# A change to a kernel

A Trainium2 kernel in Tile for eight cores. Each change is traced through the code before it is run; then its result is given, and at the end why.

## The inputs

From the reference program:

~~~python
D_MODEL = 1024
BATCH = 1
SEQ = 1024
DEPTH = 1
RMS_EPS = 1e-6
SSD_D_INNER = 2 * D_MODEL
SSD_HEADDIM = 64
SSD_N_HEADS = SSD_D_INNER // SSD_HEADDIM
SSD_N_GROUPS = 4
SSD_D_STATE = 128
SSD_CONV = 4
SSD_CHUNK = 128
SSD_CONV_DIM = SSD_D_INNER + 2 * SSD_N_GROUPS * SSD_D_STATE
MLSTM_N_HEADS = 4
MLSTM_D_V = 2 * D_MODEL
MLSTM_D_QK = D_MODEL
MLSTM_HEAD_V = MLSTM_D_V // MLSTM_N_HEADS
MLSTM_HEAD_QK = MLSTM_D_QK // MLSTM_N_HEADS
MLSTM_CONV = 4
MLSTM_CHUNK = 128
D_FF = -(-(8 * D_MODEL) // (3 * 256)) * 256
IN_SPLITS = (SSD_D_INNER,
             SSD_CONV_DIM,
             SSD_N_HEADS,
             2 * MLSTM_D_QK,
             MLSTM_D_V,
             MLSTM_D_V,
             2 * MLSTM_N_HEADS,
             2 * D_MODEL)
D_IN_PROJ = sum(IN_SPLITS)
kernel_name = "hybrid_ssd_mlstm_gated_adaln_block"
_first_inputs = setup_float32
_narrow_inputs = setup_float32
~~~

## The kernel

This version passes the check below. Parts that the changes do not touch are left out, as marked.

~~~python
import math
from contextlib import ExitStack
import concourse.bass as bass
import concourse.tile as tile
from concourse import mybir
from concourse.kernels.custom_comms import mesh
from concourse.replica_groups import get_cc_xor_peer_info
BF = mybir.dt.bfloat16
F32 = mybir.dt.float32
ALU = mybir.AluOpType
AF = mybir.ActivationFunctionType
ALL = [list(range(8))]
EPS = 1e-6
N1, N2, N3, N4 = 6, 40, 40, 26
ARENA = 184 * 1024
dt_bytes = {BF: 2, F32: 4}
LN16 = math.log(16.0)
C_Z, C_XS, C_B, C_C, C_DT = 0, 2048, 4096, 4608, 5120
C_Q, C_K, C_V, C_O, C_IF, C_G = 5152, 6176, 7200, 9248, 11296, 11304
def input_shard_spec():
    return {}
def kernel(tc, ins, outs):
    nc = tc.nc
    V, S, P, T = nc.vector, nc.scalar, nc.gpsimd, nc.tensor
    ds = bass.ds
    es = ExitStack()
    E = mybir.EngineType
    ENG = {E.PE, E.Activation, E.DVE, E.Pool}
    def route(arm, rank):
        info = get_cc_xor_peer_info(arm.logical, (arm.logical % 8) ^ rank, node_id_4=arm.node_id_4)
        return dict(pid=info.peer_pid, routing_id=info.peer_routing_id, dma_engine_mask=info.peer_dma_mask)
    def engines_between(arm, src, dst):
        base = arm.logical - arm.logical % 8
        info = get_cc_xor_peer_info(base + src, src ^ dst, node_id_4=arm.node_id_4)
        return bin(info.peer_dma_mask).count("1")
# ... lines 36 to 39 left out
    const = es.enter_context(tc.sbuf_pool(name="const", bufs=1))
# ... lines 41 to 46 left out
    held = {}
    def place(size, top=False):
        spans = sorted(held.values())
        edges = [(0, 0)] + spans + [(ARENA, ARENA)]
        holes = [(a[1], b[0]) for a, b in zip(edges, edges[1:]) if b[0] - a[1] >= size]
        if not holes:
            return None
        return holes[-1][1] - size if top else holes[0][0]
    def at(name, shape, dt, top=False):
        n = dt_bytes[dt]
        for d in shape[1:]:
            n *= d
        n = -(-n // 32) * 32
        off = held.pop("=" + name)[0] if "=" + name in held else place(n, top)
        assert off is not None, (name, n, sorted((v, k) for k, v in held.items()))
        held[name] = (off, off + n)
        return arena.tile(list(shape), dt, name=name, offset=off)
    def reserve(*sizes):
        for name, n in sizes:
            n = -(-n // 32) * 32
            off = place(n)
            held["=" + name] = (off, off + n)
    def rel(*names):
        for name in names:
            del held[name]
    def mm(shape=(128, 512), dt=F32, name="mm"):
        return pp.tile(list(shape), dt, name="mm", tag="mm")
    def sm(shape=(128, 512), dt=F32):
        return psm.tile(list(shape), dt, name="sm", tag="sm")
    def trp(shape=(128, 8, 128), dt=BF):
        return ptr.tile(list(shape), dt, name="tr", tag="tr")
    w_in = ins["w_in"][0].rearrange("(k p) c -> p k c", p=128)
    w_ada = ins["w_ada"][0].rearrange("(k p) c -> p k c", p=128)
    crow8 = const.tile([8, 128], BF, name="crow8")
    nc.sync.dma_start(out=crow8[:], in_=ins["c"][0].rearrange("(k p) -> k p", p=128))
    wada1 = at("wada1", [128, 8, 256], BF)
    nc.sync.dma_start(out=wada1[:], in_=w_ada[:, :, ds(pid * 256, 256)])
    bada = at("bada", [1, 768], BF)
    nc.sync.dma_start(out=bada[:, 0:256], in_=ins["b_ada"][:, ds(pid * 256, 256)])
    x_sb = at("x_sb", [128, 8, 1024], BF)
    xv = ins["x"][0].rearrange("(c p) d -> p c d", p=128)
    for c in range(0, 8, 2):
        nc.sync.dma_start(out=x_sb[:, c:c + 2, :], in_=xv[:, c:c + 2, :])
    for name, n in (("sqa", 2048), ("sqv", 2048), ("dgx", 2048), ("mrow1", 1024), ("mall1", 1024)):
        reserve((name, n))
    reserve(("hT0", 8192), ("gma0", 4096), ("vext0", 2056), ("vw0", 2056), ("hT1", 8192), ("wzo", 8192), ("wg", 4096),
            ("gma1", 4096), ("vext1", 2056), ("vw1", 2056), ("dtm", 2048), ("pair", 12288), ("xsT", 4096),
            ("raw6", 192), ("sp5", 160), ("l5", 160), ("cum", 320), ("dec", 128), ("expA", 128), ("expT", 128),
            ("fnrow", 2048), ("nrow", 256), ("mall2", 2048), ("gb", 1024), ("bg", 32), ("u", 32), ("mc", 32), ("mend", 36),
            ("wst", 32), ("spc", 32), ("emt", 32), ("lft", 32), ("z8", 32), ("ab", 160))
    identf = const.tile([128, 128], F32, name="identf")
    P.memset(identf[:], 0.0)
    P.affine_select(out=identf[:], in_=identf[:], pattern=[[-1, 128]], compare_op=ALU.not_equal, fill=1.0, base=0, channel_multiplier=1)
    ident = const.tile([128, 128], BF, name="ident")
    V.tensor_copy(ident[:], identf[:])
    nhalf = const.tile([128, 8], F32, name="nhalf")
    P.memset(nhalf[:], -0.5)
    onesf = const.tile([128, 128], F32, name="onesf")
    P.memset(onesf[:], 1.0)
    ones = const.tile([128, 128], BF, name="ones")
    P.memset(ones[:], 1.0)
    triuf = const.tile([128, 128], F32, name="triuf")
    P.affine_select(out=triuf[:], in_=onesf[:], pattern=[[1, 128]], compare_op=ALU.is_ge, fill=0.0, base=0, channel_multiplier=-1)
    triu = const.tile([128, 128], BF, name="triu")
    V.tensor_copy(triu[:], triuf[:])
    strict = const.tile([128, 128], BF, name="strict")
    P.affine_select(out=strict[:], in_=onesf[:], pattern=[[-1, 128]], compare_op=ALU.is_ge, fill=0.0, base=-1, channel_multiplier=1)
    nl16 = const.tile([128, 1], F32, name="nl16")
    P.memset(nl16[:], -LN16)
    cps = trp((128, 8))
    T.transpose(cps[:], crow8[:], ident[0:8, 0:8])
    cact = const.tile([128, 8], BF, name="cact")
    S.activation(cact[:], cps[:], AF.Silu)
    m1 = sm((1, 256))
    for k in range(8):
        T.matmul(m1[:], lhsT=cact[:, k:k + 1], rhs=wada1[:, k, :], start=k == 0, stop=k == 7)
    mrow1 = at("mrow1", [1, 256], F32)
    V.tensor_add(mrow1[:], m1[:], bada[:, 0:256])
    mall1 = at("mall1", [8, 256], F32)
    mesh.tile_mesh_allgather_device(tc, mall1[:], mrow1[:], "R p f -> S (R p) f", replica_groups=ALL)
    gate = const.tile([1, 4], F32, name="gate")
    nc.sync.dma_start(out=gate[0:1, 0:1], in_=mrow1[0:1, 0:1])
    def load_w(name, segs, n):
        t = at(name, [128, 8, n], BF)
        o = 0
        for off, w in segs:
            nc.sync.dma_start(out=t[:, :, o:o + w], in_=w_in[:, :, ds(off, w)])
            o += w
        return t
    hd = pid // 2
    par = pid % 2
    wv6 = load_w("wv6", [(C_V + pid * 256, 256), (C_DT + pid * 4, 4), (C_IF + 4 + hd, 1), (C_IF + hd, 1)], 262)
    prow = const.tile([1, 16], BF, name="prow")
    nc.sync.dma_start(out=prow[:, 0:4], in_=ins["ssd_dt_bias"][:, ds(pid * 4, 4)])
    nc.sync.dma_start(out=prow[:, 4:5], in_=ins["mlstm_if_bias"][:, ds(4 + hd, 1)])
    nc.sync.dma_start(out=prow[:, 5:6], in_=ins["mlstm_if_bias"][:, ds(hd, 1)])
    nc.sync.dma_start(out=prow[:, 6:10], in_=ins["ssd_a_log"][:, ds(pid * 4, 4)])
    drow = const.tile([1, 4], BF, name="drow")
    nc.sync.dma_start(out=drow[:], in_=ins["ssd_d"][:, ds(pid * 4, 4)])
    wbc = load_w("wbc", [(C_B + par * 512 + hd * 128, 128)], 128)
    cw = at("cw", [5, 5, 128], BF)
# ... lines 148 to 159 left out
    fnrow = at("fnrow", [1, 1024], BF)
    nc.sync.dma_start(out=fnrow[:], in_=ins["final_norm_w"][:].unsqueeze(0))
    nrow = at("nrow", [32, 128], BF)
# ... lines 163 to 166 left out
    ssx = const.tile([128, 8], F32, name="ssx")
    rsx = const.tile([128, 8], F32, name="rsx")
# ... lines 169 to 171 left out
    def stats(c, on_dve):
        if on_dve:
            V.scalar_tensor_tensor(sqv[:], x_sb[:, c, :], 1.0, x_sb[:, c, :], op0=ALU.mult, op1=ALU.mult, accum_out=ssx[:, c:c + 1])
        else:
            S.activation(sqa[:], x_sb[:, c, :], AF.Square, accum_out=ssx[:, c:c + 1])
    def rstd_x(hf):
        hs = slice(4 * hf, 4 * hf + 4)
        V.tensor_scalar(rsx[:, hs], ssx[:, hs], 1.0 / 1024, EPS, op0=ALU.mult, op1=ALU.add)
        P.tensor_tensor(rsx[:, hs], rsx[:, hs], nhalf[:, 0:4], op=ALU.pow)
    def diag_x(hf):
        for c in range(4 * hf, 4 * hf + 4):
            V.tensor_scalar(dgx[:, c, :], ident[:], rsx[:, c:c + 1], None, op0=ALU.mult)
    hT = [at("hT%d" % hf, [128, 8, 512], BF) for hf in range(2)]
    def x_t(hf, k):
        tp = mm((128, 4, 128)) if k % 2 else trp((128, 4, 128), F32)
        for j in range(4):
            T.matmul(tp[:, j, :], lhsT=x_sb[:, 4 * hf + j, k * 128:(k + 1) * 128], rhs=dgx[:, 4 * hf + j, :], start=True, stop=True)
        return tp[:].rearrange("p c t -> p (c t)")
    def x_evac(hf, k, tpf, on_dve):
        dst = hT[hf][:, k, :]
        if on_dve:
            V.tensor_scalar(dst, tpf, sc1[:, k:k + 1], sh1[:, k:k + 1], op0=ALU.mult, op1=ALU.add)
        else:
            S.activation(dst, tpf, AF.Identity, scale=sc1[:, k:k + 1], bias=sh1[:, k:k + 1])
# ... lines 196 to 202 left out
    sh1 = const.tile([128, 8], F32, name="sh1")
    V.tensor_copy(sh1[:].rearrange("p (r j) -> p j r", j=2), mps[:, :, 0:4])
    sc1 = const.tile([128, 8], F32, name="sc1")
# ... lines 206 to 220 left out
    par = const.tile([128, 16], F32, name="par")
# ... lines 222 to 224 left out
    dcol = const.tile([128, 4], F32, name="dcol")
# ... lines 226 to 240 left out
    wtiles = []
    done = [0]
    def pump(cap):
        while len(wtiles) < len(plan) and len(wtiles) - done[0] < cap:
            i = len(wtiles)
            src, a, b = plan[i]
            if place(a * b * 2, True) is None:
                return
            t = at("w%d" % i, [128, a, b], BF, True)
            nc.sync.dma_start(out=t[:], in_=src)
            wtiles.append(t)
    def used(n=1, cap=N4):
        for _ in range(n):
            rel("w%d" % done[0])
            done[0] += 1
        pump(cap)
# ... lines 257 to 262 left out
        ps = mm()
# ... lines 264 to 275 left out
    cwc = const.tile([128, 5, 6], F32, name="cwc")
# ... lines 277 to 280 left out
    nwc = const.tile([128, 32], F32, name="nwc")
    diagd = const.tile([128, 2, 128], BF, name="diagd")
    def conv_params():
        cwp = trp((128, 5, 6))
        for b in range(5):
            T.transpose(cwp[:, b, 0:5], cw[:, b, :], ident[0:5, 0:5])
        V.tensor_copy(cwc[:, :, 0:5], cwp[:, :, 0:5])
        for (_, _, ci, _) in blocks:
            P.affine_select(out=dgc[:, ci], in_=cwc[:, ci, 0:4].unsqueeze(2).broadcast_to([128, 4, 128]),
                            pattern=[[0, 4], [1, 128]], compare_op=ALU.is_equal, fill=0.0, base=0, channel_multiplier=-1)
        P.affine_select(out=diagd[:].rearrange("p b (j e) -> p (b j) e", e=64), in_=dcol[:].unsqueeze(2).broadcast_to([128, 4, 64]),
                        pattern=[[0, 2], [64, 2], [1, 64]], compare_op=ALU.is_equal, fill=0.0, base=0, channel_multiplier=-1)
    def proj_block(i, halves=(0, 1)):
        wt, bi, ci, dst = blocks[i]
        pre = pres[i]
        for hf in halves:
            ps = mm()
            for k in range(8):
                T.matmul(ps[:], lhsT=wt[:, k, bi * 128:(bi + 1) * 128], rhs=hT[hf][:, k, :], start=k == 0, stop=k == 7)
            V.tensor_copy(pre[:, 4 + hf * 512:4 + (hf + 1) * 512], ps[:])
    def conv_dve(i):
        wt, bi, ci, dst = blocks[i]
        pre = pres[i]
        acc = at("acc%d" % i, [128, 1024], BF)
        tmp = at("tmp%d" % i, [128, 1024], BF)
        V.tensor_scalar(acc[:], pre[:, 4:1028], cwc[:, ci, 3:4], cwc[:, ci, 4:5], op0=ALU.mult, op1=ALU.add)
        V.tensor_scalar(tmp[:], pre[:, 2:1026], cwc[:, ci, 1:2], None, op0=ALU.mult)
        V.tensor_add(acc[:], acc[:], tmp[:])
        V.scalar_tensor_tensor(acc[:], pre[:, 3:1027], cwc[:, ci, 2:3], acc[:], op0=ALU.mult, op1=ALU.add)
        V.scalar_tensor_tensor(acc[:], pre[:, 1:1025], cwc[:, ci, 0:1], acc[:], op0=ALU.mult, op1=ALU.add)
        return lambda: S.activation(dst, acc[:], AF.Silu)
    def conv_block(i):
        wt, bi, ci, dst = blocks[i]
        pre = pres[i]
        for hf in range(2):
            ps = trp((128, 512), F32)
            for s in range(4):
                T.matmul(ps[:], lhsT=dgc[:, ci, s, :], rhs=pre[:, 1 + s + hf * 512:513 + s + hf * 512], start=s == 0, stop=s == 3)
            S.activation(dst[:, hf * 512:(hf + 1) * 512], ps[:], AF.Silu, bias=cwc[:, ci, 4:5])
    A = TOT = None
    coef = const.tile([128, 5], F32, name="coef")
# ... lines 322 to 326 left out
    A, TOT = cum[:, 0], cum[:, 1]
# ... lines 328 to 346 left out
    def gs1():
        S.activation(coef[:, 0:4], par[:, 6:10], AF.Exp)
        V.tensor_scalar(coef[:, 0:4], coef[:, 0:4], -1.0, None, op0=ALU.mult)
        t5 = raw6[:, :, 0:5]
        V.tensor_scalar(raw6[:, :, 4:5], raw6[:, :, 4:5], -1.0, None, op0=ALU.mult)
        V.scalar_tensor_tensor(ab[:], t5, -1.0, t5, op0=ALU.mult, op1=ALU.max)
        S.activation(ab[:], ab[:], AF.Exp, scale=-1.0)
        S.activation(ab[:], ab[:], AF.Ln, bias=1.0)
        V.scalar_tensor_tensor(sp5[:], t5, 0.0, ab[:], op0=ALU.max, op1=ALU.add)
        V.tensor_tensor(l5[:], sp5[:], coef[:].unsqueeze(1).broadcast_to([128, 8, 5]), op=ALU.mult)
# ... lines 357 to 372 left out
    def gs_dr():
        for c in range(8):
            P.affine_select(out=gma[c // 4][:, c % 4], in_=l5[:, c, 0:4].unsqueeze(2).broadcast_to([128, 4, 128]),
                            pattern=[[0, 4], [1, 128]], compare_op=ALU.is_ge, fill=0.0, base=0, channel_multiplier=-1)
    def gs_dm(cs):
        for c in cs:
            gmf = gma[c // 4][:, c % 4].rearrange("p h l -> p (h l)")
            dm = sm()
            T.matmul(dm[:], lhsT=strict[:], rhs=gmf, start=True, stop=True)
            S.activation(gmf, dm[:], AF.Exp)
    def gs3():
        for hf in range(2):
            up = sm((1, 512))
            for j in range(4):
                T.transpose(up[:, j * 128:(j + 1) * 128], u[:, hf * 4 + j:hf * 4 + j + 1], identf[:])
            V.tensor_tensor_scan(mrow[:, hf * 512:(hf + 1) * 512], up[:], z8[0:1, 0:1].broadcast_to([1, 512]),
                                 0.0 if hf == 0 else mrow[:, 511:512], op0=ALU.max, op1=ALU.max)
    def gs4():
        for hf in range(2):
            mb = sm((128, 4, 128))
            T.matmul(mb[:].rearrange("p a b -> p (a b)"), lhsT=onesf[0:1, :], rhs=mrow[:, hf * 512:(hf + 1) * 512], start=True, stop=True)
            V.tensor_copy(mend[:, 1 + hf * 4:5 + hf * 4], mb[:, :, 127])
            dtf = at("dtf%d" % hf, [128, 4, 128], F32)
            V.tensor_tensor(dtf[:], mb[:], u[:, hf * 4:hf * 4 + 4].unsqueeze(2).broadcast_to([128, 4, 128]), op=ALU.subtract)
            P.affine_select(out=dtf[:], in_=dtf[:], pattern=[[0, 4], [1, 128]], compare_op=ALU.is_ge, fill=1e30, base=0, channel_multiplier=-1)
            for j in range(4):
                c = hf * 4 + j
                S.activation(wib[:, c, :], mb[:, j, :], AF.Exp, scale=-1.0, bias=mend[:, c:c + 1])
            S.activation(dtm[:, hf * 4:hf * 4 + 4, :], dtf[:], AF.Exp, scale=-1.0, bias=nl16[:])
        V.tensor_sub(wst[:], u[:], mend[:, 1:9])
        S.activation(wst[:], wst[:], AF.Exp, bias=nl16[:])
        V.tensor_sub(spc[:], mend[:, 0:8], mend[:, 1:9])
        S.activation(spc[:], spc[:], AF.Exp)
    def gs5():
        mcp = sm((128, 8))
        for c in range(8):
            T.transpose(mcp[:, c:c + 1], mrow[:, c * 128:(c + 1) * 128], identf[0:1, 0:1])
        V.tensor_copy(mc[:], mcp[:])
        V.tensor_add(emt[:], bg[:], mc[:])
        S.activation(emt[:], emt[:], AF.Exp, scale=-1.0)
    def gs6():
        for c in range(7):
            V.tensor_scalar(vw[c // 4][:, c % 4, :], vext[c // 4][:, c % 4, :], wst[:, c:c + 1], None, op0=ALU.mult)
    mall2 = at("mall2", [8, 512], F32)
    sh2 = const.tile([128, 8], F32, name="sh2")
    sc2 = const.tile([128, 8], F32, name="sc2")
    def mod2a():
        m2 = sm((1, 512))
        for k in range(8):
            T.matmul(m2[:], lhsT=cact[:, k:k + 1], rhs=wada2[:, k, :], start=k == 0, stop=k == 7)
        mrow2 = at("mrow2", [1, 512], F32)
        V.tensor_add(mrow2[:], m2[:], bada[:, 256:768])
        mesh.tile_mesh_allgather_device(tc, mall2[:], mrow2[:], "R p f -> S (R p) f", replica_groups=ALL)
    def mod2b():
        gbc = at("gbc", [128, 3, 1024], BF)
        mps2 = sm((128, 4, 8))
        for j in range(4):
            T.transpose(mps2[:, j, :], mall2[:, j * 128:(j + 1) * 128], identf[0:8, 0:8])
        V.tensor_copy(sh2[:].rearrange("p (r j) -> p j r", j=4), mps2[:, :, 2:4])
        V.tensor_scalar(sc2[:].rearrange("p (r j) -> p j r", j=4), mps2[:, :, 4:6], 1.0, None, op0=ALU.add)
        nps = sm((128, 32), BF)
        T.transpose(nps[:], nrow[:], ident[0:32, 0:32])
        V.tensor_copy(nwc[:, 0:16], nps[:, 0:16])
        V.tensor_scalar(nwc[:, 16:32], nps[:, 16:32], 0.5, None, op0=ALU.mult)
        gb = at("gb", [8, 512], BF)
        V.tensor_copy(gb[:], mall2[:])
        for i in range(2):
            for hf in range(2):
                ps = sm()
                r = (0, 6)[i] + hf
                T.matmul(ps[:], lhsT=ident[0:8, r:r + 1].broadcast_to([8, 128]), rhs=gb[:], start=True, stop=True)
                S.activation(gbc[:, i, hf * 512:(hf + 1) * 512], ps[:], AF.Copy, scale=(0.5, 1.0)[i])
        for hf in range(2):
            ps = sm()
            T.matmul(ps[:], lhsT=ones[0:1, :], rhs=fnrow[:, hf * 512:(hf + 1) * 512], start=True, stop=True)
            S.copy(gbc[:, 2, hf * 512:(hf + 1) * 512], ps[:])
        return gbc
    cbm = at("cbm", [128, 8, 128], BF)
    def cb_all():
        for hf in range(2):
            cb = sm((128, 4, 128))
            for j in range(4):
                c = hf * 4 + j
                T.matmul(cb[:, j, :], lhsT=bT[:, c * 128:(c + 1) * 128], rhs=cT[:, c * 128:(c + 1) * 128], start=True, stop=True)
            V.tensor_tensor(cbm[:, hf * 4:hf * 4 + 4, :], cb[:], triu[:].unsqueeze(1).broadcast_to([128, 4, 128]), op=ALU.mult)
    def exchange():
        with tc.collective(replica_groups=ALL, shared_outs=[pair[:]], sems=1, stream="pair") as cc:
            for arm in tc.SwitchCoreId([E.Pool]):
                r = arm.logical % 8
                for to in (r ^ 1, r):
                    cc.remote_dma(pair[:, r % 2], mine[:], remote_sem=cc.sems[0], **route(arm, to))
                n = engines_between(arm, r ^ 1, r) + engines_between(arm, r, r)
                cc.wait_inc(cc.sems[0], n, acquire=[pair[:]])
    def gates(c2):
        ps = mm()
        for j in range(2):
            c = c2 * 2 + j
            for k in range(8):
                T.matmul(ps[:, j * 256:(j + 1) * 256], lhsT=hT[c // 4][:, k, c % 4 * 128:c % 4 * 128 + 128], rhs=wg[:, k, :],
                         start=(k == 0 and j == 0), stop=k == 7, skip_group_check=True)
        S.activation(gsend[:, 2 * c2:2 * c2 + 2, :], ps[:].rearrange("p (a b) -> p a b", a=2), AF.Tanh, scale=0.5)
    gsend = at("gsend", [128, 8, 256], BF)
    gs1()
    gs_dr()
# ... lines 477 to 506 left out
    def scale_q():
        for b in range(2):
            V.tensor_mul(qs[:, b].rearrange("p c l -> p (c l)"), qT[b], wib[:].rearrange("p c l -> p (c l)"))
        rel("wib")
    rel("dgc", "pre0", "pre1", "pre2", "pre3", "pre4", "mine", "wv6", "wbc", "wxs", "wqk", "cw")
    rel("acc0", "tmp0", "acc3", "tmp3", "bada", "wada2", "mrow2")
    ysend = at("ysend", [128, 8, 258], BF)
# ... lines 514 to 520 left out
    def stage0(c):
        cs = slice(c * 128, (c + 1) * 128)
# ... lines 523 to 525 left out
        zs = mix2.tile([128, 256], BF, name="zs")
        S.activation(zs[:], zo[:, 0:256], AF.Silu)
        to = mix3.tile([128, 256], BF, name="to")
        S.activation(to[:], zo[:, 256:512], AF.Tanh, scale=0.5)
        tp = trp()
# ... lines 531 to 535 left out
        bk = mix3.tile([128, 5, 128], BF, name="bk")
        S.copy(bk[:], tp[:, 0:5, :])
        xv = bk[:, 0:2, :].rearrange("p b (h e) -> p (b h) e", e=64)
        xdt = mix2.tile([128, 4, 64], BF, name="xdt")
        P.tensor_tensor(xdt[:], xv, sp5[:, c, 0:4].unsqueeze(2).broadcast_to([128, 4, 64]), op=ALU.mult)
        xd = mix2.tile([128, 4, 64], BF, name="xd")
        P.tensor_tensor(xd[:], xv, dec[:, c, :].unsqueeze(2).broadcast_to([128, 4, 64]), op=ALU.mult)
        gm = gma[c // 4][:, c % 4]
        V.tensor_tensor(gm, gma[c // 4][:, c % 4], cbm[:, c, :].unsqueeze(1).broadcast_to([128, 4, 128]), op=ALU.mult)
        st[c] = (zs, to, bk, xdt, xd, gm)
    def ssd(c):
        cs = slice(c * 128, (c + 1) * 128)
        zs, to, bk, xdt, xd, gm = st[c]
        yd = sm((128, 512))
        for b in range(2):
            T.matmul(yd[:, b * 128:(b + 1) * 128], lhsT=xsT[:, b, cs], rhs=diagd[:, b, :], start=b == 0, stop=False, skip_group_check=True)
        for h in range(4):
            T.matmul(yd[:, h * 64:(h + 1) * 64], lhsT=gm[:, h, :], rhs=xdt[:, h, :], start=False, stop=h == 3, skip_group_check=True)
        y1 = mix2.tile([128, 256], BF, name="y1")
        if c > 0:
            T.matmul(yd[:, 256:512], lhsT=cT[:, cs], rhs=hstb[:], start=False, stop=True, skip_group_check=True)
        if c < 7:
            sn = sm((128, 256))
            T.matmul(sn[:], lhsT=bk[:, 2, :], rhs=xd[:].rearrange("p h e -> p (h e)"), start=True, stop=True)
            if c == 0:
                V.tensor_copy(hst[:], sn[:])
            else:
                hsc = mix2.tile([128, 256], F32, name="hsc")
                P.tensor_tensor(hsc[:].rearrange("p (h e) -> p h e", e=64), hst[:].rearrange("p (h e) -> p h e", e=64),
                                expT[:, c, :].unsqueeze(2).broadcast_to([128, 4, 64]), op=ALU.mult)
                V.tensor_tensor(hst[:], hsc[:], sn[:], op=ALU.add)
            S.copy(hstb[:], hst[:])
        if c > 0:
            yo = mix2.tile([128, 4, 64], F32, name="yo")
            V.tensor_tensor(yo[:], yd[:, 256:512].rearrange("p (h e) -> p h e", e=64), expA[:, c, :].unsqueeze(2).broadcast_to([128, 4, 64]), op=ALU.mult)
            V.tensor_tensor(y1[:], yd[:, 0:256], yo[:].rearrange("p h e -> p (h e)"), op=ALU.add)
        else:
            V.tensor_copy(y1[:], yd[:, 0:256])
        V.tensor_mul(ysend[:, c, 0:256], y1[:], zs[:])
        sqo = mix2.tile([128, 256], BF, name="sq", tag="sq")
        S.activation(sqo[:], ysend[:, c, 0:256], AF.Square, accum_out=ysend[:, c, 256:258].bitcast(F32))
    def mlstm(c):
        cs = slice(c * 128, (c + 1) * 128)
        zs, to, bk, xdt, xd, gm = st.pop(c)
        stp = sm((128, 128))
        for b in range(2):
            T.matmul(stp[:], lhsT=kT[b][:, cs], rhs=qT[b][:, cs], start=b == 0, stop=b == 1)
        pst = mix2.tile([128, 128], BF, name="pst")
        V.tensor_tensor(pst[:], stp[:], dtm[:, c, :], op=ALU.mult)
        cns = []
        if c < 7:
            for b in range(2):
                cn = sm((128, 257))
                T.matmul(cn[:], lhsT=bk[:, 3 + b, :], rhs=vw[c // 4][:, c % 4, :], start=True, stop=True)
                cns.append(cn)
        nm = mm((128, 257))
        T.matmul(nm[:], lhsT=pst[:], rhs=vext[c // 4][:, c % 4, :], start=True, stop=c == 0)
        if c > 0:
            for b in range(2):
                T.matmul(nm[:], lhsT=qs[:, b, c, :], rhs=cstb[:, b, :], start=False, stop=b == 1)
        for b, cn in enumerate(cns):
            if c == 0:
                V.tensor_copy(cst[:, b, :], cn[:])
            else:
                V.scalar_tensor_tensor(cst[:, b, :], cst[:, b, :], spc[:, c:c + 1], cn[:], op0=ALU.mult, op1=ALU.add)
        if c < 7:
            S.copy(cstb[:], cst[:])
        rd = mix2.tile([128, 1], F32, name="rd")
        V.tensor_scalar(rd[:], nm[:, 256:257], -1.0, emt[:, c:c + 1], op0=ALU.mult, op1=ALU.max)
        V.tensor_scalar(rd[:], nm[:, 256:257], rd[:], None, op0=ALU.max)
        V.reciprocal(rd[:], rd[:])
        hn = mix2.tile([128, 256], BF, name="hn")
        S.activation(hn[:], nm[:, 0:256], AF.Copy, scale=rd[:])
        sqm = mix2.tile([128, 256], BF, name="sq", tag="sq")
        S.activation(sqm[:], hn[:], AF.Square, accum_out=msend[:, c, 256:258].bitcast(F32))
        V.scalar_tensor_tensor(msend[:, c, 0:256], to[:], 1.0, hn[:], op0=ALU.add, op1=ALU.mult)
    I32 = mybir.dt.int32
    yrec = mrec = grec = None
    for i in range(10):
        if i < 8:
            stage0(i)
        if 1 <= i < 9:
# ... lines 618 to 620 left out
            if i == 8:
                mesh.tile_mesh_alltoall_device(tc, yrec[:].bitcast(I32), ysend[:].bitcast(I32), replica_groups=ALL)
        if i == 4:
            rel("hT0", "gma0")
            yrec = at("yrec", [128, 8, 258], BF)
            grec = at("grec", [128, 8, 256], BF)
        if i in (3, 8):
# ... lines 628 to 630 left out
        if i == 5:
            rel("vext0", "vw0")
            mrec = at("mrec", [128, 8, 258], BF)
            pump(N3)
    mesh.tile_mesh_alltoall_device(tc, mrec[:].bitcast(I32), msend[:].bitcast(I32), replica_groups=ALL)
    gates(3)
    mesh.tile_mesh_alltoall_device(tc, grec[:], gsend[:], replica_groups=ALL)
    rel("gma1", "xsT", "ysend", "hT1", "wzo", "wg")
    gbc = mod2b()
    nc.sync.dma_start(out=gate[0:1, 1:2], in_=mrec[0:1, 0, 256:258].bitcast(F32))
    rel("fnrow", "nrow", "mall2", "gb")
    rel("raw6", "sp5", "l5", "cum", "dec", "expA", "expT", "bg", "u", "mc", "mend", "wst", "spc", "emt", "lft", "z8", "ab")
    rel("cbm", "gsend")
    rel("vext1", "pair", "dtm", "vw1", "qs", "msend", "hst", "hstb", "cst", "cstb")
    reserve(("xown", 2048), ("tgf0", 1024), ("tgf1", 1024), ("yT", 4096), ("mT", 4096), ("gp", 4096), ("mg1", 2048), ("mg2", 2048), ("mgT", 2048), ("x1", 4096), ("x1b", 2048),
            ("xg0", 2048), ("xg1", 2048), ("junk", 2048), ("h2T", 2048), ("act", 5632), ("actT", 5632), ("xo", 2048), ("x2_0", 2048),
            ("x2_1", 2048), ("s1", 32), ("s4", 32), ("ss2", 32), ("r2", 32), ("dg2", 256), ("ss3", 32), ("r3", 32))
    xown = at("xown", [128, 1024], BF)
    nc.sync.dma_start(out=xown[:], in_=ins["x"][0, ds(pid * 128, 128), :])
    pump(N4)
    man = tc.manual_schedule(engines=ENG)
    man.__enter__()
    s1 = at("s1", [128, 1], F32)
    V.tensor_reduce(s1[:], yrec[:, :, 256:258].bitcast(F32).rearrange("p r o -> p (r o)"), axis=mybir.AxisListType.X, op=ALU.add)
    V.tensor_scalar(s1[:], s1[:], 1.0 / 2048, EPS, op0=ALU.mult, op1=ALU.add)
    P.tensor_tensor(s1[:], s1[:], nhalf[:, 0:1], op=ALU.pow)
    yT = at("yT", [128, 16, 128], BF)
    mT = at("mT", [128, 16, 128], BF)
    def to_chan(dst, rec, ncol):
        for q in range(4):
            tp = trp((128, 4, 128))
            for j in range(4):
                b = q * 4 + j
                T.transpose(tp[:, j, :], rec[:, b // 2, (b % 2) * 128:(b % 2) * 128 + 128], ident[:])
            V.tensor_tensor(dst[:, q * 4:q * 4 + 4, :], tp[:], nwc[:, ncol + q * 4:ncol + q * 4 + 4].unsqueeze(2).broadcast_to([128, 4, 128]), op=ALU.mult)
    to_chan(yT, yrec, 0)
    os_ = [mm(), mm()]
    for b in range(16):
        for hf in range(2):
            T.matmul(os_[hf][:], lhsT=yT[:, b, :], rhs=wtiles[b // 2][:, b % 2, hf * 512:(hf + 1) * 512], start=b == 0, stop=b == 15)
        if b % 2 == 1:
            used()
    s4 = at("s4", [128, 4], F32)
    V.tensor_reduce(s4[:], mrec[:, :, 256:258].bitcast(F32).rearrange("p (h r) o -> p h (r o)", r=2), axis=mybir.AxisListType.X, op=ALU.add)
    V.tensor_scalar(s4[:], s4[:], 1.0 / 512, EPS, op0=ALU.mult, op1=ALU.add)
    P.tensor_tensor(s4[:], s4[:], nhalf[:, 0:4], op=ALU.pow)
    for h in range(4):
        V.tensor_scalar(mrec[:, 2 * h:2 * h + 2, 0:256], mrec[:, 2 * h:2 * h + 2, 0:256], s4[:, h:h + 1], None, op0=ALU.mult)
    to_chan(mT, mrec, 16)
    gp = at("gp", [128, 8, 256], BF)
    V.tensor_scalar(gp[:], grec[:], 1.0, None, op0=ALU.add)
    grf = gp[:].rearrange("p r f -> p (r f)")
    mg1 = at("mg1", [128, 1024], BF)
    for hf in range(2):
        hs = slice(hf * 512, (hf + 1) * 512)
        V.scalar_tensor_tensor(mg1[:, hs], os_[hf][:], s1[:], grf[:, hs], op0=ALU.mult, op1=ALU.mult)
    mg2 = at("mg2", [128, 1024], BF)
    mgT = at("mgT", [128, 8, 128], BF)
    om = [mm(), mm()]
    for hf in range(2):
        for b in range(16):
            T.matmul(om[hf][:], lhsT=mT[:, b, :], rhs=wtiles[8 + b // 2][:, b % 2, hf * 512:(hf + 1) * 512], start=b == 0, stop=b == 15)
        hs = slice(hf * 512, (hf + 1) * 512)
        V.tensor_tensor(mg2[:, hs], om[hf][:], grf[:, 1024 + hf * 512:1024 + (hf + 1) * 512], op=ALU.mult)
        V.tensor_add(mg2[:, hs], mg2[:, hs], mg1[:, hs])
    rel("yT", "mT", "gp", "mg1")
    used(8, 0)
    og = at("og", [128, 7, 1024], BF)
    pump(N4)
    x1 = at("x1", [128, 1024], F32)
    ow = [mm(), sm()]
    def mg_t(hf):
        tp = trp((128, 4, 128))
        for j in range(4):
            T.transpose(tp[:, j, :], mg2[:, hf * 512 + j * 128:hf * 512 + (j + 1) * 128], ident[:])
        S.copy(mgT[:, hf * 4:hf * 4 + 4, :], tp[:])
    mg_t(0)
    for hf in range(2):
        for b in range(4):
            T.matmul(ow[hf][:], lhsT=mgT[:, b, :], rhs=wtiles[16 + b // 2][:, b % 2, hf * 512:(hf + 1) * 512], start=b == 0, stop=False)
    used(2)
    mg_t(1)
    ss2 = at("ss2", [128, 2], F32)
    junk = at("junk", [128, 1024], BF)
    x1b = at("x1b", [128, 1024], BF)
    for hf in range(2):
        hs = slice(hf * 512, (hf + 1) * 512)
        for b in range(4, 8):
            T.matmul(ow[hf][:], lhsT=mgT[:, b, :], rhs=wtiles[16 + b // 2][:, b % 2, hf * 512:(hf + 1) * 512], start=False, stop=b == 7)
        xg = at("xg%d" % hf, [128, 512], F32)
        V.tensor_tensor(xg[:], ow[hf][:], gbc[:, 0, hs], op=ALU.mult)
        V.tensor_add(x1b[:, hs], xg[:], xown[:, hs])
        S.activation(junk[:, hs], x1b[:, hs], AF.Square, accum_out=ss2[:, hf:hf + 1])
        P.tensor_tensor(x1[:, hs], xg[:], xown[:, hs], op=ALU.add)
    used(2)
    def rstd_of(ss, name):
        r = at(name, [128, 1], F32)
        V.tensor_add(r[:], ss[:, 0:1], ss[:, 1:2])
        V.tensor_scalar(r[:], r[:], 1.0 / 1024, EPS, op0=ALU.mult, op1=ALU.add)
        P.tensor_tensor(r[:], r[:], nhalf[:, 0:1], op=ALU.pow)
        return r
    r2 = rstd_of(ss2, "r2")
    dg2 = at("dg2", [128, 128], BF)
    V.tensor_scalar(dg2[:], ident[:], r2[:], None, op0=ALU.mult)
    P.memset(og[:], 0.0)
    h2T = at("h2T", [128, 8, 128], BF)
    for hf in range(2):
        tp = trp((128, 4, 128), F32)
        for j in range(4):
            k = hf * 4 + j
            T.matmul(tp[:, j, :], lhsT=x1b[:, k * 128:(k + 1) * 128], rhs=dg2[:], start=True, stop=True)
        for j in range(4):
            k = hf * 4 + j
            if j % 2 == 0:
                V.tensor_scalar(h2T[:, k, :], tp[:, j, :], sc2[:, k:k + 1], sh2[:, k:k + 1], op0=ALU.mult, op1=ALU.add)
            else:
                S.activation(h2T[:, k, :], tp[:, j, :], AF.Identity, scale=sc2[:, k:k + 1], bias=sh2[:, k:k + 1])
    tgs = [at("tgf%d" % i, [128, 512], BF) for i in range(2)]
    act = at("act", [128, 2816], BF)
    actT = at("actT", [128, 22, 128], BF)
    def act_t(j):
        nb = 4 if j < 5 else 2
        tp = trp((128, 4, 128))
        for b in range(nb):
            T.transpose(tp[:, b, :], act[:, j * 512 + b * 128:j * 512 + (b + 1) * 128], ident[:])
        S.copy(actT[:, j * 4:j * 4 + nb, :], tp[:, 0:nb, :])
    for j in range(6):
        n = 512 if j < 5 else 256
        w4 = wtiles[20 + 4 * j:24 + 4 * j]
        pg, pu = mm(), sm()
        for k in range(8):
            T.matmul(pg[:, 0:n], lhsT=h2T[:, k, :], rhs=w4[k // 4][:, k % 4, :], start=k == 0, stop=k == 7)
        used(2)
        for k in range(8):
            T.matmul(pu[:, 0:n], lhsT=h2T[:, k, :], rhs=w4[2 + k // 4][:, k % 4, :], start=k == 0, stop=k == 7)
        used(2)
        js = slice(j * 512, j * 512 + n)
        tg = tgs[j % 2]
        S.activation(tg[:, 0:n], pg[:, 0:n], AF.Silu)
        V.tensor_tensor(act[:, js], tg[:, 0:n], pu[:, 0:n], op=ALU.mult)
        if j > 0:
            act_t(j - 1)
    of = [mm(), mm()]
    ss3 = at("ss3", [128, 2], F32)
    for hf in range(2):
        hs = slice(hf * 512, (hf + 1) * 512)
        for i in range(22):
            if hf == 0 and i == 16:
                act_t(5)
            T.matmul(of[hf][:], lhsT=actT[:, i, :], rhs=wtiles[44 + i // 2][:, i % 2, hs], start=i == 0, stop=i == 21)
        x2 = at("x2_%d" % hf, [128, 512], F32)
        V.tensor_tensor(x2[:], of[hf][:], gbc[:, 1, hs], op=ALU.mult)
        V.tensor_add(x1[:, hs], x1[:, hs], x2[:])
        S.activation(junk[:, hs], x1[:, hs], AF.Square, accum_out=ss3[:, hf:hf + 1])
    used(11)
    rel("act", "actT", "h2T", "x1b", "mgT", "mg2", "xg0", "xg1")
    r3 = rstd_of(ss3, "r3")
    xo = at("xo", [128, 1024], BF)
    V.scalar_tensor_tensor(xo[:], x1[:], r3[:], gbc[:, 2, :], op0=ALU.mult, op1=ALU.mult)
    with tc.collective(replica_groups=ALL, shared_outs=[og[:]], sems=1) as cc:
        for arm in tc.SwitchCoreId([E.Pool]):
            r = arm.logical % 8
            if r:
                cc.remote_dma(og[:, r - 1, :], xo[:], remote_sem=cc.sems[0], **route(arm, 0))
            else:
                cc.wait_entry_barrier(synchronizes=[])
                cc.wait_inc(cc.sems[0], sum(engines_between(arm, q, 0) for q in range(1, 8)), acquire=[og[:]])
    nc.sync.dma_start(out=outs[0][0, 0:128, :], in_=xo[:])
    nc.sync.dma_start(out=outs[0][0, 128:1024, :].rearrange("(r p) d -> p r d", p=128), in_=og[:])
    man.__exit__(None, None, None)
    es.close()
~~~

## The check

Each version is built for the chip and then run in the instruction-level simulator with its race detector on. The run must end, and the outputs must be finite and agree with the reference within bounds. A version can fail by a data race, a semaphore race, a deadlock, NaN or inf, wrong values, a read of memory that it has not written, or a refusal by the build. The simulator fills memory that was never written with NaN and refuses most reads of bytes that still belong to an earlier tile. Tile gives a tile its slot at its first write; tiles of one tag take their slots in the order in which the code first writes them, while other ready work may be reordered; a deadlock over slots is found when the kernel is built.

## Change 1, to the kernel above

~~~diff
--- before.py
+++ after.py
@@ -111,6 +111,8 @@
     V.tensor_copy(triu[:], triuf[:])
     strict = const.tile([128, 128], BF, name="strict")
     P.affine_select(out=strict[:], in_=onesf[:], pattern=[[-1, 128]], compare_op=ALU.is_ge, fill=0.0, base=-1, channel_multiplier=1)
+    epsx = const.tile([128, 1], F32, name="epsx")
+    P.memset(epsx[:], EPS)
     nl16 = const.tile([128, 1], F32, name="nl16")
     P.memset(nl16[:], -LN16)
     cps = trp((128, 8))
@@ -424,7 +426,6 @@
         V.tensor_add(mrow2[:], m2[:], bada[:, 256:768])
         mesh.tile_mesh_allgather_device(tc, mall2[:], mrow2[:], "R p f -> S (R p) f", replica_groups=ALL)
     def mod2b():
-        gbc = at("gbc", [128, 3, 1024], BF)
         mps2 = sm((128, 4, 8))
         for j in range(4):
             T.transpose(mps2[:, j, :], mall2[:, j * 128:(j + 1) * 128], identf[0:8, 0:8])
@@ -436,17 +437,16 @@
         V.tensor_scalar(nwc[:, 16:32], nps[:, 16:32], 0.5, None, op0=ALU.mult)
         gb = at("gb", [8, 512], BF)
         V.tensor_copy(gb[:], mall2[:])
-        for i in range(2):
-            for hf in range(2):
-                ps = sm()
-                r = (0, 6)[i] + hf
-                T.matmul(ps[:], lhsT=ident[0:8, r:r + 1].broadcast_to([8, 128]), rhs=gb[:], start=True, stop=True)
-                S.activation(gbc[:, i, hf * 512:(hf + 1) * 512], ps[:], AF.Copy, scale=(0.5, 1.0)[i])
-        for hf in range(2):
-            ps = sm()
+        return gb
+    def bcast(i, hf):
+        ps = sm()
+        if i < 2:
+            r = (0, 6)[i] + hf
+            T.matmul(ps[:], lhsT=ident[0:8, r:r + 1].broadcast_to([8, 128]), rhs=gb[:], start=True, stop=True)
+            S.activation(gbc[:, i, hf * 512:(hf + 1) * 512], ps[:], AF.Copy, scale=(0.5, 1.0)[i])
+        else:
             T.matmul(ps[:], lhsT=ones[0:1, :], rhs=fnrow[:, hf * 512:(hf + 1) * 512], start=True, stop=True)
             S.copy(gbc[:, 2, hf * 512:(hf + 1) * 512], ps[:])
-        return gbc
     cbm = at("cbm", [128, 8, 128], BF)
     def cb_all():
         for hf in range(2):
@@ -573,7 +573,11 @@
             V.tensor_copy(y1[:], yd[:, 0:256])
         V.tensor_mul(ysend[:, c, 0:256], y1[:], zs[:])
         sqo = mix2.tile([128, 256], BF, name="sq", tag="sq")
-        S.activation(sqo[:], ysend[:, c, 0:256], AF.Square, accum_out=ysend[:, c, 256:258].bitcast(F32))
+        if c == 7:
+            V.scalar_tensor_tensor(sqo[:], ysend[:, c, 0:256], 1.0, ysend[:, c, 0:256], op0=ALU.mult, op1=ALU.mult,
+                                   accum_out=ysend[:, c, 256:258].bitcast(F32))
+        else:
+            S.activation(sqo[:], ysend[:, c, 0:256], AF.Square, accum_out=ysend[:, c, 256:258].bitcast(F32))
     def mlstm(c):
         cs = slice(c * 128, (c + 1) * 128)
         zs, to, bk, xdt, xd, gm = st.pop(c)
@@ -636,103 +640,113 @@
     gates(3)
     mesh.tile_mesh_alltoall_device(tc, grec[:], gsend[:], replica_groups=ALL)
     rel("gma1", "xsT", "ysend", "hT1", "wzo", "wg")
-    gbc = mod2b()
+    gb = mod2b()
+    gbc = at("gbc", [128, 3, 1024], BF)
     nc.sync.dma_start(out=gate[0:1, 1:2], in_=mrec[0:1, 0, 256:258].bitcast(F32))
-    rel("fnrow", "nrow", "mall2", "gb")
     rel("raw6", "sp5", "l5", "cum", "dec", "expA", "expT", "bg", "u", "mc", "mend", "wst", "spc", "emt", "lft", "z8", "ab")
-    rel("cbm", "gsend")
+    rel("cbm", "gsend", "mall2", "nrow")
     rel("vext1", "pair", "dtm", "vw1", "qs", "msend", "hst", "hstb", "cst", "cstb")
-    reserve(("xown", 2048), ("tgf0", 1024), ("tgf1", 1024), ("yT", 4096), ("mT", 4096), ("gp", 4096), ("mg1", 2048), ("mg2", 2048), ("mgT", 2048), ("x1", 4096), ("x1b", 2048),
-            ("xg0", 2048), ("xg1", 2048), ("junk", 2048), ("h2T", 2048), ("act", 5632), ("actT", 5632), ("xo", 2048), ("x2_0", 2048),
-            ("x2_1", 2048), ("s1", 32), ("s4", 32), ("ss2", 32), ("r2", 32), ("dg2", 256), ("ss3", 32), ("r3", 32))
+    reserve(("xown", 2048), ("tgf0", 1024), ("tgf1", 1024), ("yT", 4096), ("mT", 4096), ("gp", 4096), ("mg1", 2048), ("mg2", 2048), ("mgT", 2048),
+            ("x1b", 2048), ("junk", 2048), ("h2T", 2048), ("act", 5632), ("actT", 5632), ("us", 2080), ("xo", 2048),
+            ("s1", 32), ("s4", 32), ("ss2", 32), ("r2", 32), ("dg2", 256), ("ss3", 32), ("r7", 32), ("r3", 32))
     xown = at("xown", [128, 1024], BF)
     nc.sync.dma_start(out=xown[:], in_=ins["x"][0, ds(pid * 128, 128), :])
     pump(N4)
     man = tc.manual_schedule(engines=ENG)
     man.__enter__()
+    AX = mybir.AxisListType.X
+    yT = at("yT", [128, 16, 128], BF)
+    mT = at("mT", [128, 16, 128], BF)
+    def to_chan(dst, rec, ncol, q):
+        tp = trp((128, 4, 128))
+        for j in range(4):
+            b = q * 4 + j
+            T.transpose(tp[:, j, :], rec[:, b // 2, (b % 2) * 128:(b % 2) * 128 + 128], ident[:])
+        V.tensor_tensor(dst[:, q * 4:q * 4 + 4, :], tp[:], nwc[:, ncol + q * 4:ncol + q * 4 + 4].unsqueeze(2).broadcast_to([128, 4, 128]), op=ALU.mult)
+    def scale_w(i, row):
+        V.tensor_tensor(wtiles[i][:], wtiles[i][:], gbc[:, row, :].unsqueeze(1).broadcast_to([128, 2, 1024]), op=ALU.mult)
+    for q in range(4):
+        to_chan(yT, yrec, 0, q)
     s1 = at("s1", [128, 1], F32)
-    V.tensor_reduce(s1[:], yrec[:, :, 256:258].bitcast(F32).rearrange("p r o -> p (r o)"), axis=mybir.AxisListType.X, op=ALU.add)
+    V.tensor_reduce(s1[:], yrec[:, :, 256:258].bitcast(F32).rearrange("p r o -> p (r o)"), axis=AX, op=ALU.add)
     V.tensor_scalar(s1[:], s1[:], 1.0 / 2048, EPS, op0=ALU.mult, op1=ALU.add)
     P.tensor_tensor(s1[:], s1[:], nhalf[:, 0:1], op=ALU.pow)
-    yT = at("yT", [128, 16, 128], BF)
-    mT = at("mT", [128, 16, 128], BF)
-    def to_chan(dst, rec, ncol):
-        for q in range(4):
-            tp = trp((128, 4, 128))
-            for j in range(4):
-                b = q * 4 + j
-                T.transpose(tp[:, j, :], rec[:, b // 2, (b % 2) * 128:(b % 2) * 128 + 128], ident[:])
-            V.tensor_tensor(dst[:, q * 4:q * 4 + 4, :], tp[:], nwc[:, ncol + q * 4:ncol + q * 4 + 4].unsqueeze(2).broadcast_to([128, 4, 128]), op=ALU.mult)
-    to_chan(yT, yrec, 0)
+    s4 = at("s4", [128, 4], F32)
+    V.tensor_reduce(s4[:], mrec[:, :, 256:258].bitcast(F32).rearrange("p (h r) o -> p h (r o)", r=2), axis=AX, op=ALU.add)
+    V.tensor_scalar(s4[:], s4[:], 1.0 / 512, EPS, op0=ALU.mult, op1=ALU.add)
+    P.tensor_tensor(s4[:], s4[:], nhalf[:, 0:4], op=ALU.pow)
+    for h in range(4):
+        V.tensor_scalar(mrec[:, 2 * h:2 * h + 2, 0:256], mrec[:, 2 * h:2 * h + 2, 0:256], s4[:, h:h + 1], None, op0=ALU.mult)
+    gp = at("gp", [128, 8, 256], BF)
+    mg1 = at("mg1", [128, 1024], BF)
     os_ = [mm(), mm()]
     for b in range(16):
         for hf in range(2):
             T.matmul(os_[hf][:], lhsT=yT[:, b, :], rhs=wtiles[b // 2][:, b % 2, hf * 512:(hf + 1) * 512], start=b == 0, stop=b == 15)
+        if b in (3, 4):
+            bcast(0, b - 3)
+        if b in (9, 11, 13, 14):
+            to_chan(mT, mrec, 16, {9: 0, 11: 1, 13: 2, 14: 3}[b])
         if b % 2 == 1:
             used()
-    s4 = at("s4", [128, 4], F32)
-    V.tensor_reduce(s4[:], mrec[:, :, 256:258].bitcast(F32).rearrange("p (h r) o -> p h (r o)", r=2), axis=mybir.AxisListType.X, op=ALU.add)
-    V.tensor_scalar(s4[:], s4[:], 1.0 / 512, EPS, op0=ALU.mult, op1=ALU.add)
-    P.tensor_tensor(s4[:], s4[:], nhalf[:, 0:4], op=ALU.pow)
-    for h in range(4):
-        V.tensor_scalar(mrec[:, 2 * h:2 * h + 2, 0:256], mrec[:, 2 * h:2 * h + 2, 0:256], s4[:, h:h + 1], None, op0=ALU.mult)
-    to_chan(mT, mrec, 16)
-    gp = at("gp", [128, 8, 256], BF)
     V.tensor_scalar(gp[:], grec[:], 1.0, None, op0=ALU.add)
     grf = gp[:].rearrange("p r f -> p (r f)")
-    mg1 = at("mg1", [128, 1024], BF)
+    scale_w(16, 0)
     for hf in range(2):
         hs = slice(hf * 512, (hf + 1) * 512)
         V.scalar_tensor_tensor(mg1[:, hs], os_[hf][:], s1[:], grf[:, hs], op0=ALU.mult, op1=ALU.mult)
+    for i in (17, 18, 19):
+        scale_w(i, 0)
     mg2 = at("mg2", [128, 1024], BF)
     mgT = at("mgT", [128, 8, 128], BF)
+    def mg_t(hf):
+        tp = trp((128, 4, 128))
+        for j in range(4):
+            T.transpose(tp[:, j, :], mg2[:, hf * 512 + j * 128:hf * 512 + (j + 1) * 128], ident[:])
+        S.copy(mgT[:, hf * 4:hf * 4 + 4, :], tp[:])
+    ow = [sm(), sm()]
+    for hf in range(2):
+        T.matmul(ow[hf][:], lhsT=ident[:], rhs=xown[:, hf * 512:(hf + 1) * 512], start=True, stop=False, skip_group_check=True)
     om = [mm(), mm()]
     for hf in range(2):
         for b in range(16):
             T.matmul(om[hf][:], lhsT=mT[:, b, :], rhs=wtiles[8 + b // 2][:, b % 2, hf * 512:(hf + 1) * 512], start=b == 0, stop=b == 15)
+            if hf == 1 and b == 9:
+                mg_t(0)
         hs = slice(hf * 512, (hf + 1) * 512)
         V.tensor_tensor(mg2[:, hs], om[hf][:], grf[:, 1024 + hf * 512:1024 + (hf + 1) * 512], op=ALU.mult)
         V.tensor_add(mg2[:, hs], mg2[:, hs], mg1[:, hs])
     rel("yT", "mT", "gp", "mg1")
     used(8, 0)
-    og = at("og", [128, 7, 1024], BF)
+    og = at("og", [128, 7, 1030], BF)
+    P.memset(og[:], 0.0)
     pump(N4)
-    x1 = at("x1", [128, 1024], F32)
-    ow = [mm(), sm()]
-    def mg_t(hf):
-        tp = trp((128, 4, 128))
-        for j in range(4):
-            T.transpose(tp[:, j, :], mg2[:, hf * 512 + j * 128:hf * 512 + (j + 1) * 128], ident[:])
-        S.copy(mgT[:, hf * 4:hf * 4 + 4, :], tp[:])
-    mg_t(0)
+    PIECES = ((0, 0, 512), (1, 0, 256), (1, 256, 512))
     for hf in range(2):
         for b in range(4):
-            T.matmul(ow[hf][:], lhsT=mgT[:, b, :], rhs=wtiles[16 + b // 2][:, b % 2, hf * 512:(hf + 1) * 512], start=b == 0, stop=False)
+            T.matmul(ow[hf][:], lhsT=mgT[:, b, :], rhs=wtiles[16 + b // 2][:, b % 2, hf * 512:(hf + 1) * 512], start=False, stop=False, skip_group_check=True)
     used(2)
     mg_t(1)
-    ss2 = at("ss2", [128, 2], F32)
+    ss2 = at("ss2", [128, 4], F32)
     junk = at("junk", [128, 1024], BF)
     x1b = at("x1b", [128, 1024], BF)
-    for hf in range(2):
-        hs = slice(hf * 512, (hf + 1) * 512)
+    for i, (hf, a, e) in enumerate(PIECES):
+        cs = slice(hf * 512 + a, hf * 512 + e)
         for b in range(4, 8):
-            T.matmul(ow[hf][:], lhsT=mgT[:, b, :], rhs=wtiles[16 + b // 2][:, b % 2, hf * 512:(hf + 1) * 512], start=False, stop=b == 7)
-        xg = at("xg%d" % hf, [128, 512], F32)
-        V.tensor_tensor(xg[:], ow[hf][:], gbc[:, 0, hs], op=ALU.mult)
-        V.tensor_add(x1b[:, hs], xg[:], xown[:, hs])
-        S.activation(junk[:, hs], x1b[:, hs], AF.Square, accum_out=ss2[:, hf:hf + 1])
-        P.tensor_tensor(x1[:, hs], xg[:], xown[:, hs], op=ALU.add)
+            T.matmul(ow[hf][:, a:e], lhsT=mgT[:, b, :], rhs=wtiles[16 + b // 2][:, b % 2, cs], start=False, stop=b == 7, skip_group_check=True)
+        S.activation(junk[:, cs], ow[hf][:, a:e], AF.Square, accum_out=ss2[:, i:i + 1])
+        V.tensor_copy(x1b[:, cs], ow[hf][:, a:e])
+        if i == 1:
+            V.tensor_scalar(ss2[:, 3:4], ss2[:, 0:1], ss2[:, 1:2], 1024 * EPS, op0=ALU.add, op1=ALU.add)
     used(2)
-    def rstd_of(ss, name):
-        r = at(name, [128, 1], F32)
-        V.tensor_add(r[:], ss[:, 0:1], ss[:, 1:2])
-        V.tensor_scalar(r[:], r[:], 1.0 / 1024, EPS, op0=ALU.mult, op1=ALU.add)
-        P.tensor_tensor(r[:], r[:], nhalf[:, 0:1], op=ALU.pow)
-        return r
-    r2 = rstd_of(ss2, "r2")
+    r2 = at("r2", [128, 1], F32)
+    V.tensor_scalar(r2[:], ss2[:, 2:3], ss2[:, 3:4], 1.0 / 1024, op0=ALU.add, op1=ALU.mult)
+    P.tensor_tensor(r2[:], r2[:], nhalf[:, 0:1], op=ALU.pow)
     dg2 = at("dg2", [128, 128], BF)
     V.tensor_scalar(dg2[:], ident[:], r2[:], None, op0=ALU.mult)
-    P.memset(og[:], 0.0)
+    for i in (1, 2):
+        for hf in range(2):
+            bcast(i, hf)
     h2T = at("h2T", [128, 8, 128], BF)
     for hf in range(2):
         tp = trp((128, 4, 128), F32)
@@ -754,6 +768,7 @@
         for b in range(nb):
             T.transpose(tp[:, b, :], act[:, j * 512 + b * 128:j * 512 + (b + 1) * 128], ident[:])
         S.copy(actT[:, j * 4:j * 4 + nb, :], tp[:, 0:nb, :])
+    fold = {2: (44, 45, 46), 3: (47, 48, 49), 4: (50, 51, 52), 5: (53, 54)}
     for j in range(6):
         n = 512 if j < 5 else 256
         w4 = wtiles[20 + 4 * j:24 + 4 * j]
@@ -768,34 +783,53 @@
         tg = tgs[j % 2]
         S.activation(tg[:, 0:n], pg[:, 0:n], AF.Silu)
         V.tensor_tensor(act[:, js], tg[:, 0:n], pu[:, 0:n], op=ALU.mult)
+        for i in fold.get(j, ()):
+            scale_w(i, 1)
         if j > 0:
             act_t(j - 1)
     of = [mm(), mm()]
-    ss3 = at("ss3", [128, 2], F32)
-    for hf in range(2):
-        hs = slice(hf * 512, (hf + 1) * 512)
-        for i in range(22):
-            if hf == 0 and i == 16:
+    ss3 = at("ss3", [128, 1], F32)
+    us = at("us", [128, 1030], BF)
+    xo = at("xo", [128, 1024], BF)
+    r3 = at("r3", [128, 1], F32)
+    r7 = at("r7", [128, 7], F32)
+    S.activation(r3[:], nhalf[:, 0:1], AF.Square)
+    S.activation(r3[:], r3[:], AF.Sqrt)
+    for i, (hf, a, e) in enumerate(PIECES):
+        cs = slice(hf * 512 + a, hf * 512 + e)
+        if i < 2:
+            T.matmul(of[hf][:], lhsT=ident[:], rhs=x1b[:, hf * 512:(hf + 1) * 512], start=True, stop=False, skip_group_check=True)
+        for b in range(22):
+            if i == 0 and b == 16:
                 act_t(5)
-            T.matmul(of[hf][:], lhsT=actT[:, i, :], rhs=wtiles[44 + i // 2][:, i % 2, hs], start=i == 0, stop=i == 21)
-        x2 = at("x2_%d" % hf, [128, 512], F32)
-        V.tensor_tensor(x2[:], of[hf][:], gbc[:, 1, hs], op=ALU.mult)
-        V.tensor_add(x1[:, hs], x1[:, hs], x2[:])
-        S.activation(junk[:, hs], x1[:, hs], AF.Square, accum_out=ss3[:, hf:hf + 1])
+            T.matmul(of[hf][:, a:e], lhsT=actT[:, b, :], rhs=wtiles[44 + b // 2][:, b % 2, cs], start=False, stop=b == 21, skip_group_check=True)
+        S.activation(junk[:, cs], of[hf][:, a:e], AF.Square, accum_out=us[:, 1024 + 2 * i:1026 + 2 * i].bitcast(F32))
+        V.tensor_tensor(us[:, cs], of[hf][:, a:e], gbc[:, 2, cs], op=ALU.mult)
+        ps = slice(cs.start, 1030 if i == 2 else cs.stop)
+        with tc.collective(replica_groups=ALL, shared_outs=[og[:, :, ps]], sems=1, stream="out%d" % i) as cc:
+            for arm in tc.SwitchCoreId([E.Pool]):
+                r = arm.logical % 8
+                if r:
+                    cc.remote_dma(og[:, r - 1, ps].bitcast(I32), us[:, ps].bitcast(I32), remote_sem=cc.sems[0], **route(arm, 0))
+                else:
+                    cc.wait_entry_barrier(synchronizes=[])
+                    cc.wait_inc(cc.sems[0], sum(engines_between(arm, q, 0) for q in range(1, 8)), acquire=[og[:, :, ps]])
     used(11)
-    rel("act", "actT", "h2T", "x1b", "mgT", "mg2", "xg0", "xg1")
-    r3 = rstd_of(ss3, "r3")
-    xo = at("xo", [128, 1024], BF)
-    V.scalar_tensor_tensor(xo[:], x1[:], r3[:], gbc[:, 2, :], op0=ALU.mult, op1=ALU.mult)
-    with tc.collective(replica_groups=ALL, shared_outs=[og[:]], sems=1) as cc:
-        for arm in tc.SwitchCoreId([E.Pool]):
-            r = arm.logical % 8
-            if r:
-                cc.remote_dma(og[:, r - 1, :], xo[:], remote_sem=cc.sems[0], **route(arm, 0))
-            else:
-                cc.wait_entry_barrier(synchronizes=[])
-                cc.wait_inc(cc.sems[0], sum(engines_between(arm, q, 0) for q in range(1, 8)), acquire=[og[:]])
-    nc.sync.dma_start(out=outs[0][0, 0:128, :], in_=xo[:])
-    nc.sync.dma_start(out=outs[0][0, 128:1024, :].rearrange("(r p) d -> p r d", p=128), in_=og[:])
+    V.tensor_reduce(ss3[:], us[:, 1024:1030].bitcast(F32), axis=AX, op=ALU.add)
+    S.activation(r3[:], ss3[:], AF.Sqrt, scale=1.0 / 1024, bias=epsx[:])
+    V.reciprocal(r3[:], r3[:])
+    V.tensor_scalar(xo[:], us[:, 0:1024], r3[:], None, op0=ALU.mult)
+    o = outs[0][0].rearrange("(r p) d -> p r d", p=128)
+    nc.sync.dma_start(out=o[:, 0, :], in_=xo[:])
+    V.tensor_reduce(r7[:], og[:, :, 1024:1030].bitcast(F32), axis=AX, op=ALU.add)
+    S.activation(r7[:], r7[:], AF.Sqrt, scale=1.0 / 1024, bias=epsx[:])
+    V.reciprocal(r7[:], r7[:])
+    for q in range(7):
+        if q < 5:
+            V.tensor_scalar(og[:, q, 0:1024], og[:, q, 0:1024], r7[:, q:q + 1], None, op0=ALU.mult)
+        else:
+            S.activation(og[:, q, 0:1024], og[:, q, 0:1024], AF.Copy, scale=r7[:, q:q + 1])
+    for a, e in ((0, 1), (1, 3), (3, 5), (5, 6), (6, 7)):
+        nc.sync.dma_start(out=o[:, 1 + a:1 + e, :], in_=og[:, a:e, 0:1024])
     man.__exit__(None, None, None)
     es.close()
~~~

### Trace

1. Hunks in order.
   - `epsx`: a new const column, set to EPS.
   - `mod2b` now returns `gb`. The six broadcast matmuls move to `bcast(i, hf)`, which takes one `sm` bank and reads `gb` or `fnrow`.
   - `ssd(7)`: the sum of squares moves from ScalarE to VectorE.
   - Release and reserve lists: `gb` and `fnrow` stay held; `x1`, `xg*`, `x2_*` go; `us` and `r7` come.
   - SSD out-projection loop: `to_chan` per q, `bcast(0, ..)` and the `mT` transposes are interleaved.
   - `scale_w` multiplies weight tiles 16 to 19 and 44 to 54 in place.
   - `ow` becomes two `sm` banks opened by an identity matmul over `xown`; `mg_t(0)` moves inside the `om` loop.
   - `og` becomes [128,7,1030] and its memset moves up.
   - Residuals are accumulated in PSUM, and the last bank is split by PIECES.
   - The final send becomes three collectives; the normalisation moves to the receiver.

2. Names. `bcast` reads `gb` and `gbc` as variables of `kernel`. They are bound by `gb = mod2b()` and `gbc = at(...)`, and the first call is at `b in (3, 4)`. The `gb` inside `mod2b` is a local that is returned. `I32` is bound before the i loop. `ps` is local in `bcast` and `gates`, so the later slice named `ps` disturbs neither.

3. Who writes `gbc` before its readers? Row 0 comes from `bcast(0,0)` and `bcast(0,1)`, before `scale_w(16, 0)`. Rows 1 and 2 come from `for i in (1, 2)` after `dg2`, before `scale_w(i, 1)` at j=2 and before `us`. The `gb` bytes are not released, and neither is `fnrow`. `mall2` and `nrow` are released only after `mod2b` has read them.

4. Arena. `us` is 2060 bytes, rounded to 2080, and the reservation agrees. `ss2` [128,4] is 16 bytes in 32; `r7` is 28 in 32. `og` is 7*1030*2 = 14420, rounded to 14432. Does it still fit, since yT+mT+gp+mg1 is only 14336? `used(8, 0)` has just freed w8 to w15, eight tiles of 4096, with no pump in between. The reserve list drops 12288 bytes and gains 2112, while `gb` and `fnrow` keep 3072, so the total demand falls. The exact hole positions depend on tiles in left-out lines.

5. Do the scaled weight tiles exist when indexed? At `scale_w(16, 0)`, done is 8 and the cap of 26 permits tiles up to index 33. At j=2, done is 20+12 = 32, so the cap reaches past the plan's last index, 54. `fold` lists 44-46, 47-49, 50-52 and 53-54: eleven tiles, each once, matching `wtiles[44 + b // 2]` for b to 21. Each scaling follows its load and precedes its matmul as a tracked dependency on one tile. The broadcast operand is [128,2,1024] against [128,2,1024].

6. PE and VectorE waits in the out-projections. At b=9 PE transposes `mrec`, which waits for VectorE's s4 scaling. Those VectorE instructions precede it and need `mrec` and the GpSimd pow, not `os_`. At b=9, 11, 13 and 14, q=0 to 3 fill `mT`, and each evacuation needs only its transpose. `mg1` then drains `os_`, which allows the `om` banks. `mg_t(0)` at hf=1, b=9 waits for `mg2[:, 0:512]`, written from the finished `om[0]`. VectorE's earlier work, `scale_w(17..19)`, needs only loads and `gbc`. No cycle appears. The transposes write a `tr` bank, so the open `om[1]` group keeps its bits.

7. Can two live `sm` tiles in `ow` block? Between their identity matmuls and the last `x1b` copy no other `sm()` is written: `bcast(0, ..)` comes before and `bcast(1, ..)` after. Hence two slots suffice. The buffer count is in left-out lines 41 to 46 and is not printed. The next `bcast` on PE waits for reads that do not depend on it.

8. PSUM accumulation. `ow[hf]` gets one `start=True` identity matmul over all 512 columns, and all later ones have `start=False`. The Trainium skill's PSUM page says the first matmul clears the bank's bits and sets those of its columns, so later ones add. `ow[1]` columns 256:512 are therefore still accumulating correctly when piece 2 runs after piece 1's `stop`; the page says `last_mm` has no effect. `of` repeats this with `x1b`, opened for i=0 and i=1 only, while piece 2 reuses `of[1]`.

9. Bank conflict? Piece 2 makes PE write `ow[1]` while ScalarE and VectorE read columns 0:256 of the same bank. Both accesses go through one PSUM tile, and Tile orders any two engines on one bank within a tensor. The pair `S.activation(junk...)` and `V.tensor_copy(x1b...)` is ordered the same way. This costs time only.

10. Arithmetic. The old value was ow*gate + x; now the gate is folded into the weight columns and x enters through the identity, which is equal up to bf16 rounding. `ss2[:, 3:4]` = s0 + s1 + 1024*EPS after i=1, then (s2 + that)/1024, which is mean + EPS; pow -0.5 follows. The FFN residual is now the bf16 `x1b`, an added rounding of about 0.4 percent at most per element, comparable to the bf16 output. `us` = x2 * `gbc` row 2, then times r3, with r3 = 1/sqrt(sum/1024 + EPS): the same norm. The early Square and Sqrt of `nhalf` leave 0.5 in `r3`, which is overwritten.

11. New operands. `accum_out=us[:, 1024 + 2 * i:...]` starts at byte 2048 + 4i, a multiple of 4. The `og` row is 2060 bytes, also a multiple of 4, so the int32 and fp32 views align. The widths 512, 256 and 262 are even. `ssd(7)` puts its fp32 accumulator at byte 512 of a 516-byte row, aligned, on the engine whose same instruction form stands in `stats`. GpSimd receives no PSUM operand.

12. Collectives. Piece 0 sends columns 0:512, piece 1 sends 512:768, piece 2 sends 768:1030 with all three partial sums, since ScalarE wrote 1024:1030 by then. The receive regions are disjoint, and the sources are disjoint from the next piece's writes. Each has its own `sems=1` and stream, so can one wait be met by another's increments? No: rank 0 waits on each `cc.sems[0]` separately for its own seven senders. `P.memset(og[:], 0.0)` writes all 1030 columns before each `shared_outs` region is offered. Rank 0's GpSimd waits for piece 0 before piece 1, but the senders need nothing later from it. VectorE and PE do not wait on GpSimd in that loop.

13. Tail. `r7` reads `og[:, :, 1024:1030]`, acquired by the third wait; columns 0:768 are acquired by the other two. Other ranks hold zeros: sqrt(EPS) = 1e-3, the reciprocal is 1000, and 0*1000 = 0, finite. The ranges (0,1), (1,3), (3,5), (5,6), (6,7) cover all seven rows. Removing the last `rel` removes no wait, because nothing is placed afterwards.

14. Weighing. No printed line leads to a fault. Left open are the `sm` slot count and hole fragmentation, where total demand falls, and the builder's treatment of three streams. The riskiest new access is the remote write into slices of `og`, closed by the early full memset together with `wait_inc(..., acquire=[og[:, :, ps]])` per piece. The forecast is that the version passes.

Verdict before the run: it passes the check (chance of passing: 77 in 100).

### Result

The version passed the check.

## Why change 1 passed

A near version produced NaN or inf:

~~~text
concourse.bass_interp.WorkerFailure: Worker process crashed during simulation: 3 (exit code 1), 4 (exit code 1), 5 (exit code 1), 6 (exit code 1), 7 (exit code 1), 8 (exit code 1)
Worker 3 raised bass_rust.NonfiniteError: us_3539 has 3 nan elements, 0.0089456106870229%
(The other workers' errors are in this exception's `raised`, and on stderr.)
~~~

From that version to this one:

~~~diff
--- before.py
+++ after.py
@@ -811,5 +811,5 @@
                 r = arm.logical % 8
                 if r:
-                    cc.remote_dma(og[:, r - 1, ps], us[:, ps], remote_sem=cc.sems[0], **route(arm, 0))
+                    cc.remote_dma(og[:, r - 1, ps].bitcast(I32), us[:, ps].bitcast(I32), remote_sem=cc.sems[0], **route(arm, 0))
                 else:
                     cc.wait_entry_barrier(synchronizes=[])
~~~

The place most likely to break is the tail of `us`. Its columns 1024:1030 are declared BF but hold three fp32 sums, written through `accum_out=us[:, 1024 + 2 * i:1026 + 2 * i].bitcast(F32)`. Read as bf16, the low half of such a sum is arbitrary bits and can be a NaN pattern although the sum is finite.

The near version sent `us[:, ps]` as bf16. Its message counts 3 NaN elements at 0.0089456 percent, which is 3 in 33536 = 128 * 262. That matches the last piece, columns 768:1030, the only send that includes the sums. The rule comes from the message: the simulator refused non-finite elements of `us`. Tying it to this send's view rests on the differing lines and the count.

`us[:, ps].bitcast(I32)` on both sides sends the same bytes as integers, so no half is judged as a float. The view is legal in shape: starts 0, 512 and 768 and widths 512, 256 and 262 are even, and a row is 2060 bytes.

The other readers stay clean. The sums are read as F32 in both reductions, and the scalings and output DMAs take only 0:1024. The passing kernel's `yrec` and `mrec` exchanges, whose rows also carry F32 sums, use `.bitcast(I32)` too.

On a chip. No chip run of this version is shown, and a pass in the simulator leaves that open.

The trace in hindsight. The forecast was right, but its reasons missed the deciding point. Step 11 checked that "the int32 and fp32 views align" and never asked why the send is int32; step 14 named the remote write into `og` and closed it by memset and `acquire`, not by the view.

Step 12 is false in "Rank 0's GpSimd waits for piece 0 before piece 1": by default `cc.wait_inc` executes nothing and holds no engine; later accesses to the acquired slice wait.

Step 4's totals recount: 12288 dropped, 2112 gained, 3072 kept, 14432 for `og`. Step 7's two `sm` slots and step 4's hole positions rested on left-out lines; the result settles that this build found space and no slot deadlock.

To carry over. When a change packs fp32 sums into spare columns of a bf16 tile and sends the row, check the dtype of every access that covers those columns: a bf16 view can show NaN halves of finite sums, while an int32 view moves the same bytes.
